# A change to a kernel

A Trainium2 kernel in raw Bass for eight cores. Each change is traced through the code before it is run; then its result is given, and at the end why.

## The inputs

From the reference program:

~~~python
D_MODEL = 1024
BATCH = 1
SEQ = 512
DEPTH = 1
HEAD_DIM = 64
ATTN_SCALE = HEAD_DIM ** -0.5
NSA_HEADS = 8
NSA_KV = 2
NSA_REP = NSA_HEADS // NSA_KV
NSA_WIDTH = NSA_HEADS * HEAD_DIM
CMP_LEN = 32
CMP_STRIDE = 16
CMP_HIDDEN = 256
SEL_LEN = 64
SEL_TOPN = 8
NSA_WINDOW = 512
SWA_HEADS = 8
SWA_KV = 2
SWA_REP = SWA_HEADS // SWA_KV
SWA_WIDTH = SWA_HEADS * HEAD_DIM
SWA_WINDOW = 128
Q_BLOCK = 128
D_FF = 2816
FFN_RES = 0.5
RMS_EPS = 1e-6
NEG_INF = -1e30
SEL_BONUS = 1e4
IN_SIZES = (NSA_WIDTH, 2 * NSA_KV * HEAD_DIM, 2 * NSA_KV * HEAD_DIM, 2 * NSA_KV * HEAD_DIM,
            3 * NSA_HEADS, SWA_WIDTH, 2 * SWA_KV * HEAD_DIM, 2 * D_MODEL)
IN_WIDTH = NSA_WIDTH + 6 * NSA_KV * HEAD_DIM + 3 * NSA_HEADS + SWA_WIDTH + 2 * SWA_KV * HEAD_DIM + 2 * D_MODEL
kernel_name = "hybrid_nsa_swa_sink_macaron_adaln"
_drawn_inputs = setup_inputs
def setup_inputs(seed: int = 0) -> dict:
    key = jax.random.key(seed)
    ks = jax.random.split(key, 25)
    L, D = DEPTH, D_MODEL
    def nrm(k, shape, scale):
        return jax.random.normal(k, shape, jnp.float32) * scale
    return {
        "x": nrm(ks[0], (BATCH, SEQ, D), 1.0),
        "c": nrm(ks[1], (BATCH, D), 1.0),
        "w_ada": nrm(ks[2], (L, D, 9 * D), D ** -0.5),
        "b_ada": nrm(ks[3], (L, 9 * D), 0.01),
        "g_ffn1": 1.0 + nrm(ks[4], (L, D), 0.02),
        "w1_gate": nrm(ks[5], (L, D, D_FF), D ** -0.5),
        "w1_up": nrm(ks[6], (L, D, D_FF), D ** -0.5),
        "w1_down": nrm(ks[7], (L, D_FF, D), D_FF ** -0.5),
        "g_mix": 1.0 + nrm(ks[8], (L, D), 0.02),
        "w_in": nrm(ks[9], (L, D, IN_WIDTH), D ** -0.5),
        "cmp_pos_k": nrm(ks[10], (L, CMP_LEN, HEAD_DIM), 0.1),
        "cmp_w1_k": nrm(ks[11], (L, CMP_LEN, HEAD_DIM, CMP_HIDDEN), (CMP_LEN * HEAD_DIM) ** -0.5),
        "cmp_w2_k": nrm(ks[12], (L, CMP_HIDDEN, HEAD_DIM), CMP_HIDDEN ** -0.5),
        "cmp_pos_v": nrm(ks[13], (L, CMP_LEN, HEAD_DIM), 0.1),
        "cmp_w1_v": nrm(ks[14], (L, CMP_LEN, HEAD_DIM, CMP_HIDDEN), (CMP_LEN * HEAD_DIM) ** -0.5),
        "cmp_w2_v": nrm(ks[15], (L, CMP_HIDDEN, HEAD_DIM), CMP_HIDDEN ** -0.5),
        "sinks": nrm(ks[16], (L, SWA_KV, SWA_REP), 1.0),
        "w_up_a": nrm(ks[17], (L, NSA_WIDTH, D), NSA_WIDTH ** -0.5),
        "w_up_b": nrm(ks[18], (L, SWA_WIDTH, D), SWA_WIDTH ** -0.5),
        "w_out": nrm(ks[19], (L, D, D), D ** -0.5),
        "g_ffn2": 1.0 + nrm(ks[20], (L, D), 0.02),
        "w2_gate": nrm(ks[21], (L, D, D_FF), D ** -0.5),
        "w2_up": nrm(ks[22], (L, D, D_FF), D ** -0.5),
        "w2_down": nrm(ks[23], (L, D_FF, D), D_FF ** -0.5),
        "g_final": 1.0 + nrm(ks[24], (D,), 0.02),
    }
def setup_inputs(seed=0):
    import zlib
    import numpy as np
    out = dict(_drawn_inputs(seed))
    spreads = {}
    factors = {'b_ada': 4.536,
     'g_ffn1': 6.8,
     'g_mix': 7.871,
     'cmp_pos_k': 8.0,
     'cmp_pos_v': 33.032,
     'g_ffn2': 7.691,
     'g_final': 8.091,
     'sinks': 8.0}
    for name, (base, spread) in spreads.items():
        noise = np.random.default_rng([zlib.crc32(name.encode()), seed]).standard_normal(out[name].shape)
        drawn = base * np.exp(spread * noise) if base else spread * noise
        out[name] = __import__('jax').numpy.asarray(drawn.astype(out[name].dtype))
    for name, factor in factors.items():
        out[name] = (out[name] * factor).astype(out[name].dtype)
    return out
~~~

## The kernel

This version passes the check below. Parts that the changes do not touch are left out, as marked.

~~~python
import math
from contextlib import ExitStack
import numpy as np
import concourse.bass as bass
from concourse import mybir
F32 = mybir.dt.float32
F32R = mybir.dt.float32r
I32 = mybir.dt.int32
ALU = mybir.AluOpType
ACT = mybir.ActivationFunctionType
AX = mybir.AxisListType
CORES = 8
P = 128
D = 1024
DT = D // P
T = 512
QT = T // P
# ... lines 18 to 20 left out
FT = FF // P
GROUPS = FT // 2
DH = 64
HEADS = 8
# ... lines 25 to 27 left out
CMP_LEN, CMP_STRIDE = 32, 16
NCB = T // CMP_STRIDE
# ... lines 30 to 36 left out
HALF = D // 2
X_TILES = 2
HT = T // 2
V_G, V_SLOPE, V_SINK, V_FLAG = 72, 104, 108, 112
V_END = 113
B_ALL, B_SWA, B_CMP = 0, T, T + 2 * P
# ... lines 43 to 51 stand in the diff
CHUNKS = -(-FF // CH)
chunk_width = lambda c: min(CH, FF - c * CH)
SLOT = 2048
# ... lines 55 to 64 left out
STREAM = Q + [n for both in zip(CW1["k"], CW1["v"]) for n in both] + GM[0] + GM[1] + UP[0] + UP[1] + OUT + GU[0]
# ... lines 66 to 77 left out
def counter():
    n = [0]
    def step(by=1):
# ... lines 81 to 83 left out
def split_terms(hi_a, lo_a, hi_b, lo_b):
    return ((hi_a, hi_b), (lo_a, hi_b), (hi_a, lo_b))
def allocate(nc, ctx):
# ... lines 87 to 89 left out
    def at(name, shape, dt, kb):
        return nc.alloc_sbuf_tensor_at(name, shape, dt, offset=base + int(kb * 1024))
# ... lines 92 to 96 left out
    k.at, k.sem = at, sem
    k.bank = [ctx.enter_context(nc.psum_tensor(f"bank{i}", [P, 512], F32)) for i in range(8)]
    k.hT = at("hT", [P, DT, T], F32, 0)
    k.uh = at("u_hi", [P, DT, T], F32R, 16)
    k.ul = at("u_lo", [P, DT, T], F32R, 32)
    k.vec = at("vec", [P, V_END], F32, 48)
    k.mod_raw = at("mod_raw", [P, 72], F32, 48.5)
    k.mod = at("mod", [P, 72], F32, 48.875)
    k.gain = at("gain", [P, 3, DT], F32, 49.25)
    k.gate = at("gate", [P, 3, DT], F32, 49.375)
    k.stat = at("stat", [P, 4, QT], F32, 49.5)
    k.rstd = at("rstd", [P, QT], F32, 49.5625)
    k.ones = at("ones", [P, 1], F32, 49.625)
    k.half = at("minus_half_mean", [P, 1], F32, 50.125)
    k.warm = at("table_warmer", [P, 1], F32, 49.6875)
# ... lines 112 to 117 left out
    k.idF = at("identF", [P, P], F32, 50.5)
    k.cw2 = at("cmp_w2", [P, 2, 2, DH], F32, 51)
    k.cpos = at("cmp_pos", [P, 2, CMP_LEN // 2], F32, 52)
    k.wgn = at("w_nsa_gates", [P, DT, 3 * HEADS], F32, 52.25)
    k.tab = at("distance_tables", [P, B_END], F32, 53.25)
    def parts(name, shape, raw_kb, hi_kb):
# ... lines 124 to 131 stand in the diff
    k.sil = at("f1_sil", [P, 2, T], F32, 122)
# ... lines 133 to 139 stand in the diff
    k.vraw = at("v_w_raw", [P, DT, 3 * P], F32, 170)
    k.vlo = at("v_w_lo", [P, DT, 3 * P], F32R, 170)
# ... lines 142 to 148 stand in the diff
            "kb": at("kT_sliding", [P, 2 * P], F32, 4)}
    k.v = at("values", [P, QT, 3, P], F32, 5)
    k.blk = at("cmp_blocks", [P, 2, CMP_LEN // 2, KV, NCB], F32, 142)
# ... lines 152 to 166 left out
    k.sq = at("own_squares", [P, DT, OWN], F32, 16)
    k.xn = at("own_xn", [P, DT, OWN], F32, 18)
# ... lines 169 to 176 left out
def norm_buffers(k, n, sq, total, xn, u32, ss, bc):
    s, at = Record(), k.at
    s.sq = at(f"sq{n}", [P, 4, T], F32, sq)
    s.sum = at(f"sq_sum{n}", [P, T], F32, total)
    s.xn = [at(f"xn{n}_{j}", [P, T], F32, kb) for j, kb in enumerate(xn)]
    s.u32 = [at(f"u32_{n}_{j}", [P, T], F32, kb) for j, kb in enumerate(u32)]
    s.s_sq, s.s_sum, s.s_sqmm, s.s_chain = (k.sem(f"n{n}_{x}") for x in ("sq", "sum", "sqmm", "chain"))
    s.s_rstd, s.s_bc, s.s_xn = (k.sem(f"n{n}_{x}") for x in ("rstd", "bc", "xn"))
    s.s_uh, s.s_u32, s.s_ul = (k.sem(f"n{n}_{x}") for x in ("uh", "u32", "ul"))
    s.ss, s.bc = [k.bank[i] for i in ss], [k.bank[i] for i in bc]
    return s
def tokens_of(half):
    return slice(0, T) if half is None else slice(half * HT, (half + 1) * HT)
def norm_scalar_square(k, s, act, t, half=None):
    if t >= 4:
        act.wait_ge(s.s_sum, (half or 0) * (DT - 2) + max(1, t - 4))
    cols = tokens_of(half)
    k.nc.scalar.activation(s.sq[:, t % 4, cols], k.hT[:, t, cols], ACT.Square).then_inc(s.s_sq, 1)
def norm_sum(k, s, eng, builder, t, half=None):
    eng.wait_ge(s.s_sq, (half or 0) * DT + t + 1)
    if t > 1 or half:
        eng.wait_ge(s.s_sum, (half or 0) * (DT - 2) + t - 1)
    cols = tokens_of(half)
    builder.tensor_tensor(s.sum[:, cols], s.sq[:, 0, cols] if t == 1 else s.sum[:, cols], s.sq[:, t % 4, cols],
                          ALU.add).then_inc(s.s_sum, 1)
def norm_tensor_sums(k, s, pe, half=None):
    cols, h = tokens_of(half), half or 0
    for first, squares in ((True, s.sum[:, cols]), (False, s.sq[:, (DT - 1) % 4, cols])):
# ... lines 205 to 212 left out
def norm_tensor_broadcast(k, s, pe, half=None):
    cols, h = tokens_of(half), half or 0
    pe.wait_ge(s.s_rstd, h + 1)
    for q in range((cols.stop - cols.start) // P):
        rstd = k.rstd[:, cols.start // P + q:cols.start // P + q + 1]
        mm = k.nc.tensor.matmul(s.bc[h][:, q * P:(q + 1) * P], rstd.to_broadcast([P, P]), k.idF[:, :],
                                start=True, stop=True)
    mm.then_inc(s.s_bc, 1)
def vector_rsqrt(k, dve, chain, total, rstd, done, before=0):
    parts, cols = rstd.shape
    v, i, half, y = (k.stat[0:parts, j, 0:cols] for j in range(4))
    V = k.nc.vector
# ... lines 225 to 235 left out
    for step in range(3):
# ... lines 237 to 245 left out
def norm_xn(k, s, eng, builder, rms, t, half=None):
    if t >= 3:
        eng.wait_ge(s.s_u32, (half or 0) * DT + t - 2)
    cols = tokens_of(half)
    builder.tensor_tensor(s.xn[t % 3][:, cols], k.hT[:, t, cols], rms, ALU.mult).then_inc(s.s_xn, 1)
def norm_low(k, s, eng, builder, t, half=None):
    eng.wait_ge(s.s_u32, (half or 0) * DT + t + 1)
    cols = tokens_of(half)
    builder.tensor_tensor(k.ul[:, t, cols], s.u32[t % 3][:, cols], k.uh[:, t, cols].bitcast(F32), ALU.subtract)\
        .then_inc(s.s_ul, 1)
def norm_scalar_modulate(k, s, act, A, B, t, half=None):
    cols, h = tokens_of(half), half or 0
    act.wait_ge(s.s_xn, h * DT + t + 1)
    k.nc.scalar.activation(k.uh[:, t, cols], s.xn[t % 3][:, cols], ACT.Identity, bias=B[:, t:t + 1],
                           scale=A[:, t:t + 1]).then_inc(s.s_uh, 1)
    if t >= 3:
        act.wait_ge(s.s_ul, h * DT + t - 2)
    k.nc.scalar.activation(s.u32[t % 3][:, cols], s.xn[t % 3][:, cols], ACT.Identity, bias=B[:, t:t + 1],
                           scale=A[:, t:t + 1]).then_inc(s.s_u32, 1)
def split_hi(k, act, hi, raw, done):
    k.nc.scalar.activation(hi, raw, ACT.Copy).then_inc(done, 1)
def split_lo(builder, lo, raw, hi, done):
    builder.tensor_tensor(lo, raw, hi.bitcast(F32), ALU.subtract).then_inc(done, 1)
def build(nc, a):
    with ExitStack() as ctx:
# ... lines 271 to 282 stand in the diff
        s_gate, s_up, s_sil = pair("gate"), pair("up"), pair("silu")
        s_hid, s_hid_hi, s_hid_lo = pair("hid"), pair("hid_hi"), pair("hid_lo")
        s_raw_dn = pair("dn_in")
        s_dn_hi, s_dn_lo, s_dn_mm, s_bank = S("f1_dn_hi"), S("f1_dn_lo"), S("f1_down"), S("f1_down_bank_free")
        s_kv_in, s_k_hi, s_k_lo, s_v_hi, s_v_lo = S("kv_w_in"), S("k_w_hi"), S("k_w_lo"), S("v_w_hi"), S("v_w_lo")
        s_slot = [S(f"slot_in{j}") for j in range(SLOTS)]
        s_used = S("slot_used")
        s_k, s_k_out, s_v, s_v_out = S("k_projected"), S("k_copied"), S("v_projected"), S("v_copied")
# ... lines 291 to 325 left out
            pe.wait_ge(s_slot[PLACE[i]], 16 * loads)
        GLAST = GROUPS - 1
# ... lines 328 to 348 stand in the diff
                order.append((b, p))
                turned[b, p] = len(order)
# ... lines 351 to 359 left out
        def scores_bank(b, p):
# ... lines 361 to 364 left out
            return bank[g if b == "kb" else 2 + g][:, pr * w:(pr + 1) * w]
        with nc.Block() as block:
# ... lines 367 to 421 stand in the diff
                    if g == 2:
# ... lines 423 to 429 stand in the diff
                    elif g == 4:
# ... lines 431 to 438 stand in the diff
                        sp.wait_ge(s_used, FREED_BY[i])
                    elif j == 0:
                        sp.wait_ge(s_up[1], GROUPS)
                    elif j == 2:
                        sp.wait_ge(s_dn_mm, DT * GLAST)
# ... lines 444 to 452 left out
                    elif j == 12:
                        sp.wait_ge(s_k, KTS)
                        sp.wait_ge(s_v, QT)
                    sp.dma_start(k.slot[j][:, :], a.stream[i]).then_inc(s_slot[j], 16)
                sp.wait_ge(s_h3, 3)
                sp.dma_start(a.out.rearrange("(t p) n -> p t n", p=P), k.out[:, :, :]).then_inc(s_store, 16)
                sp.wait_ge(s_store, 16)
# ... lines 460 to 475 stand in the diff
                    norm_sum(k, n2, pool, G, t, 1)
                pool.wait_ge(s_bank, DT * GROUPS + DT)
                G.tensor_copy(k.ho[:, :, :], k.hT[:, :, OWN0:T]).then_inc(s_ho, 1)
                for t in range(DT):
                    pool.wait_ge(n2.s_u32, DT + t + 1)
                    G.tensor_copy(k.uo[:, t], n2.u32[t % 3][:, OWN0:T]).then_inc(s_uo, 1)
                wide = lambda x: x.unsqueeze(2).to_broadcast([P, DT, OWN])
                pool.wait_ge(s_h2, 2)
                G.tensor_tensor(k.hg[:, :, :], k.ho[:, :, :], wide(k.gain[:, 2]), ALU.mult).then_inc(n3.s_u, 1)
                pool.wait_ge(s_h3, 2)
                G.tensor_tensor(k.hg[:, :, :], k.ho[:, :, :], wide(k.vec[:, V_G + 3 * DT:V_G + 4 * DT]), ALU.mult)\
                    .then_inc(n4.s_u, 1)
            @block.scalar
# ... lines 489 to 506 stand in the diff
                        act.wait_ge(s_raw_dn[s], (g + 1) * 16)
                        split_hi(k, act, hi[:, s], raw[:, s], s_dn_hi)
                def silu(g, s):
                    act.wait_ge(s_gate[s], g + 1)
                    if g >= 1:
                        act.wait_ge(s_hid[s], g)
                    A.activation(k.sil[:, s], gu_bank(g, s, 0)[:, :], ACT.Silu).then_inc(s_sil[s], 1)
# ... lines 514 to 545 stand in the diff
                act.wait_ge(s_ada_used, len(ADA_ORDER))
                split_hi(k, act, k.vhi[:, :, :], k.vraw[:, :, :], s_v_hi)
                def square2(half, t):
                    act.wait_ge(s_bank, DT * (GLAST + half) + t + 1)
# ... lines 550 to 621 left out
                exps("kb")
# ... lines 623 to 643 left out
                def own_squares(o, h_done):
                    for h in range(2):
                        act.wait_ge(h_done, h + 1)
                        tiles = slice(h * QT, (h + 1) * QT)
# ... lines 648 to 650 left out
                for c in range(CHUNKS):
# ... lines 652 to 658 left out
                    A.activation(k.hidT2[:, c % 2, 0:n].rearrange("p f i -> p (f i)"), bank[4 + c % 2][:, 0:n * OWN],
                                 ACT.Copy).then_inc(s_hT2_out, 1)
                rows_out(STREAM[-1], s_d2_out)
                own_squares(n4, s_h3)
            @block.vector
# ... lines 664 to 689 stand in the diff
                def hidden(g, s):
                    dve.wait_ge(s_sil[s], g + 1)
                    dve.wait_ge(s_up[s], g + 1)
                    V.tensor_tensor(k.hid[:, s], k.sil[:, s], gu_bank(g, s, 1)[:, :], ALU.mult)\
                        .then_inc(s_hid[s], 1)
                def hidden_lo(g, s):
                    dve.wait_ge(s_hid_hi[s], g + 1)
                    x = g % 2 * 2 + s
                    V.tensor_tensor(k.hidl[:, x], k.hid[:, s], k.hidh[:, x].bitcast(F32), ALU.subtract)\
                        .then_inc(s_hid_lo[s], 1)
                def add_down(g, m):
                    dve.wait_ge(s_dn_mm, g * DT + m + 1)
# ... lines 702 to 758 stand in the diff
                            dve.wait_ge(s_k_hi, i + 1)
                            split_lo(V, k.klo[:, i], k.kraw[:, i], k.khi[:, i], s_k_lo)
                        dve.wait_ge(s_ada_used, len(ADA_ORDER))
                        V.tensor_tensor(k.mod[:, 3 * DT:], k.mod_raw[:, 3 * DT:], k.vec[:, 3 * DT:9 * DT], ALU.add)\
                            .then_inc(s_mod, 1)
                        dve.wait_ge(s_mod, 3)
# ... lines 765 to 915 left out
                for h in range(2):
                    tiles = slice(h * QT, (h + 1) * QT)
# ... lines 918 to 933 left out
            def _(pe):
                M = nc.tensor.matmul
                def gate_up(g, s, kts, parts=(0, 1)):
                    _, hi, lo = gu_parts(g, s)
                    for part in parts:
                        out = gu_bank(g, s, part)[:, :]
                        for kt in kts:
                            for j, (w, x) in enumerate(split_terms(hi[:, part, kt], lo[:, part, kt],
                                                                   k.uh[:, kt], k.ul[:, kt])):
                                mm = M(out, w, x, start=(kt == 0 and j == 0), stop=(kt == DT - 1 and j == 2))
# ... lines 944 to 958 stand in the diff
                            for j, (l, r) in enumerate(split_terms(hi[:, s, w], lo[:, s, w], k.hidh[:, x], k.hidl[:, x])):
                                mm = M(bank[4 + m % 4][:, :], l, r, start=(s == 0 and j == 0), stop=(s == 1 and j == 2))
                        mm.then_inc(s_dn_mm, 1)
                def down_last(half, m):
                    _, hi, lo = k.dn_last
# ... lines 964 to 970 left out
                    elif u >= len(LAST_BANKS):
                        pe.wait_ge(s_bank, GLAST * DT + u - len(LAST_BANKS) + 1)
                    for s in range(2):
                        x = GLAST % 2 * 2 + s
                        for j, (l, r) in enumerate(split_terms(hi[:, s, w], lo[:, s, w], k.hidh[:, x, cols],
                                                               k.hidl[:, x, cols])):
# ... lines 977 to 1004 stand in the diff
                for m in range(DT):
                    if m == 2:
# ... lines 1007 to 1043 left out
                def both_halves(out, x, w, n, first, last):
                    for h in range(2):
                        mm = M(out[h * OWN:(h + 1) * OWN, 0:n], x, w[:, h * n:(h + 1) * n], start=first, stop=last,
                               skip_group_check=True)
# ... lines 1048 to 1247 left out
    return np.concatenate([every, slide, cmp_], axis=1).astype(np.float32), (t >= CMP_LEN - 1).astype(np.float32)
def kernel(**inputs):
# ... lines 1250 to 1254 left out
    at = {"qn": 0, "kc": 512, "vc": 640, "ks": 768, "vs": 896, "kw": 1024, "vw": 1152, "gn": 1280, "qs": 1304,
          "kb": 1816, "vb": 1944, "ga": 2072, "gb": 2072 + D}
    tiles = lambda w: w.reshape(-1, P, w.shape[-1])
    part = lambda name, n: w_in[:, at[name]:at[name] + n]
# ... lines 1259 to 1267 left out
    put(Q, tiles(np.concatenate([part("qn", HEADS * DH)[:, head_order], part("qs", HEADS * DH)[:, head_order]],
                                axis=1)))
# ... lines 1270 to 1277 left out
    gate_order = (np.arange(2)[:, None, None] * 3 + np.arange(3)[None, :, None]
                  + np.arange(PAIRS)[None, None, :] * 6).reshape(-1)
    by_output = lambda w: w.reshape(DT, P, FT, P).transpose(2, 1, 0, 3)
# ... lines 1281 to 1287 stand in the diff
        wgn=tiles(part("gn", 3 * HEADS)[:, gate_order]).transpose(1, 0, 2),
        cw2=np.stack([x[n][0].reshape(2, P, DH).transpose(1, 0, 2) for n in ("cmp_w2_k", "cmp_w2_v")], axis=1),
        cpos=np.stack([x[n][0].reshape(CMP_LEN // 2, P).T for n in ("cmp_pos_k", "cmp_pos_v")], axis=1),
        stream=np.stack([blocks[n] for n in STREAM]), ident=np.eye(P, dtype=np.float32))
    shared = {n: np.ascontiguousarray(v) for n, v in shared.items()}
    vec = [cols(x["b_ada"][0])] + [cols(x[n].reshape(D)) for n in ("g_ffn1", "g_mix", "g_ffn2", "g_final")]
    vec += [halves(np.asarray(SLOPES, np.float32)), halves(x["sinks"].reshape(HEADS))]
    cores = []
# ... lines 1296 to 1309 stand in the diff
    r = run(nc, [{f"in_{n}": v for n, v in core.items()} for core in cores], core_ids=list(range(CORES)))
    return np.concatenate([np.ascontiguousarray(r.results[core]["out_T"].T) for core in range(CORES)], axis=0)[None]
~~~

## The check

Each version is built for the chip and then run in the instruction-level simulator with its race detector on. The run must end, and the outputs must be finite and agree with the reference within bounds. A version can fail by a data race, a semaphore race, a deadlock, NaN or inf, wrong values, a read of memory that it has not written, or a refusal by the build. The simulator fills memory that was never written with NaN and refuses most reads of bytes that still belong to an earlier tile.

## Change 1, to the kernel above

~~~diff
--- before.py
+++ after.py
@@ -43,9 +43,14 @@
 B_END = B_CMP + NCB
 ADA_ORDER = [c * DT + t for t in range(DT) for c in (0, 1)] + list(range(2 * DT, 9 * DT))
 ADA_RING = 4
-ADA_FIRST = 16
-ADA_EXTRA = 8
+ADA_EXTRA = 4
+ADA_BUFS = ADA_RING + ADA_EXTRA
+ADA_GATE = 3 * DT
 ADA_PER_GROUP = 6
+FIRST = 4
+FIRST_W = FIRST * 2 * P
+SLICES = 5
+WARM = 12
 K_TILES = ["kc", "vc", "ks", "kw", "kb"]
 KTS = len(K_TILES)
 CH = 512
@@ -124,8 +129,9 @@
         return (at(f"f1_raw_{name}", shape, F32, raw_kb), at(f"f1_hi_{name}", shape, F32R, hi_kb),
                 at(f"f1_lo_{name}", shape, F32R, raw_kb))
     k.gu = parts("gu", [P, 2, 2, DT, P], 58, 74)
-    k.gu_early = [parts(f"gu_early{s}", [P, 2, DT, P], kb, kb + 8) for s, kb in enumerate((150, 182))]
+    k.first = parts("first", [P, SLICES, FIRST, 2, P], 150, 170)
     k.dn = parts("dn", [P, 2, D], 90, 98)
+    k.dn_early = parts("dn_early", [P, 2, D], 150, 158)
     k.dn_last = parts("dn_last", [P, 2, D], 58, 66)
     k.hidh = at("f1_hid_hi", [P, 4, T], F32R, 106)
     k.hidl = at("f1_hid_lo", [P, 4, T], F32R, 114)
@@ -133,7 +139,9 @@
     k.hid = at("f1_hid", [P, 2, T], F32, 126)
     k.ada = at("ada_ring", [P, ADA_RING, D], F32, 130)
     k.cbc = at("c_broadcast", [P, D], F32, 146)
-    k.ada_extra = [at(f"ada_extra{j}", [P, D], F32, kb) for j, kb in enumerate((166, 170, 174, 178, 118, 122, 126, 198))]
+    k.ada_extra = [at(f"ada_extra{j}", [P, D], F32, kb) for j, kb in enumerate((190, 194, 198, 202))]
+    k.c_row = at("c_row", [1, D], F32, 112)
+    k.ones_row = at("ones_row", [1, P], F32, 116)
     k.kraw = at("k_w_raw", [P, KTS, DT, P], F32, 150)
     k.klo = at("k_w_lo", [P, KTS, DT, P], F32R, 150)
     k.khi = at("k_w_hi", [P, KTS, DT, P], F32R, 182)
@@ -142,7 +150,8 @@
     k.vhi = at("v_w_hi", [P, DT, 3 * P], F32R, 130)
     k.uo = at("u_own", [P, DT, OWN], F32, 202)
     k.ho = at("h_own", [P, DT, OWN], F32, 204)
-    k.norm1 = norm_buffers(k, 1, sq=90, total=98, xn=(106, 108, 110), u32=(112, 114, 116), ss=(4,), bc=(5,))
+    k.sq1 = at("sq1", [P, 4, T], F32, 90)
+    k.y1 = [at(f"y1_{j}", [P, T], F32, kb) for j, kb in enumerate((106, 108, 110))]
     k.rms1 = at("rms1_broadcast", [P, T], F32, 100)
     k.norm2 = norm_buffers(k, 2, sq=142, total=122, xn=(124, 126, 128), u32=(110, 112, 118), ss=(2, 6), bc=(3, 7))
     k.kT = {"ks": at("kT_selected", [P, T], F32, 0), "kw": at("kT_window", [P, T], F32, 2),
@@ -271,12 +280,18 @@
         k = allocate(nc, ctx)
         S = k.sem
         bank = k.bank
-        n1, n2 = k.norm1, k.norm2
+        n2 = k.norm2
         s_vec, s_c, s_consts, s_idf, s_ones = S("vec_in"), S("c_in"), S("consts_in"), S("identity_in"), S("ones_set")
         s_x = [S(f"x_in{part}") for part in range(DT // X_TILES)]
         s_csil = S("c_silu")
-        s_ada_raw = [S(f"ada_in{j}") for j in range(ADA_RING + ADA_EXTRA)]
+        s_ada_raw = [S(f"ada_in{j}") for j in range(ADA_BUFS)]
         s_ada_used, s_rms1 = S("ada_used"), S("rms1_copied")
+        s_c_spread = S("c_spread")
+        s_sq1, s_ss1, s_chain1, s_rstd1, s_bc1 = (S(f"n1_{x}") for x in ("sq", "sums", "chain", "rstd", "bc"))
+        s_y1, s_uh1, s_ul1 = (S(f"n1_{x}") for x in ("y", "uh", "ul"))
+        s_slice_in = [S(f"first_in{j}") for j in range(SLICES)]
+        s_slice_hi, s_slice_lo, s_step = S("first_hi"), S("first_lo"), S("first_step")
+        bank_ss1, bank_bc1 = bank[7], bank[6]
         s_mod1, s_mod = S("mod1_ready"), S("mod_ready")
         pair = lambda name: [S(f"f1_{name}{s}") for s in range(2)]
         s_raw_gu, s_gu_hi, s_gu_lo = pair("gu_in"), pair("gu_hi"), pair("gu_lo")
@@ -328,21 +343,19 @@
         row_halves = [slice(h * HALF // 2, (h + 1) * HALF // 2) for h in range(2)]
         LAST_BANKS = (4, 5, 6, 7, 0, 1)
         V_BANK = (2, 3, 7, 5)
-        early = ADA_FIRST + 4
-        ada_of_group = [[early], list(range(early + 1, 3 * DT))]
-        ada_of_group += [list(range(i, i + ADA_PER_GROUP)) for i in range(3 * DT, len(ADA_ORDER), ADA_PER_GROUP)]
+        ada_of_group = [[], [], list(range(ADA_GATE, ADA_GATE + ADA_PER_GROUP))]
+        ada_of_group += [list(range(i, i + ADA_PER_GROUP))
+                         for i in range(ADA_GATE + ADA_PER_GROUP, len(ADA_ORDER), ADA_PER_GROUP)]
         ada_of_group += [[] for _ in range(GROUPS - len(ada_of_group))]
-        def ada_buffer(i):
-            first = ADA_RING + ADA_EXTRA
-            j = i if i < first else (i - first) % ADA_RING
-            return j, 1 + (i - first) // ADA_RING if i >= first else 0
         def ada_weights(i):
-            j, _ = ada_buffer(i)
+            j = i % ADA_BUFS
             return k.ada[:, j] if j < ADA_RING else k.ada_extra[j - ADA_RING][:, :]
         def gu_parts(g, s):
-            return [x[:, :] for x in k.gu_early[s]] if g == 1 else [x[:, s] for x in k.gu]
+            return [x[:, s] for x in k.gu]
+        def dn_parts(g):
+            return k.dn_last if g == GLAST else k.dn_early if g == 1 else k.dn
         def gu_bank(g, s, part):
-            return bank[6 + part if (g, s) == (1, 0) else part * 2 + s]
+            return bank[(4 if g == 1 else 0) + part * 2 + s]
         turned, order = {}, []
         for b in BR:
             for p in range(PAIRS):
@@ -367,55 +380,53 @@
             @block.sync
             def _(sp):
                 def load_ada(i):
-                    j, before = ada_buffer(i)
-                    if before:
-                        last = max(x for x in range(i) if ada_buffer(x)[0] == j)
-                        sp.wait_ge(s_ada_used, last + 1)
-                    sp.dma_start(ada_weights(i), a.w_ada[ADA_ORDER[i]]).then_inc(s_ada_raw[j], 16)
+                    if i >= ADA_BUFS:
+                        sp.wait_ge(s_ada_used, i - ADA_BUFS + 1)
+                    sp.dma_start(ada_weights(i), a.w_ada[ADA_ORDER[i]]).then_inc(s_ada_raw[i % ADA_BUFS], 16)
+                def load_slice(kt):
+                    if kt >= SLICES:
+                        sp.wait_ge(s_step, kt - SLICES + 1)
+                    sp.dma_start(k.first[0][:, kt % SLICES].rearrange("p f c n -> p (f c n)"), a.gu_first[kt])\
+                        .then_inc(s_slice_in[kt % SLICES], 16)
                 def load_gu(g, s):
-                    if g == 1:
-                        sp.wait_ge(s_gu_lo[s], 1)
-                    elif g == 2:
-                        sp.wait_ge(s_up[s], 1)
-                        sp.wait_ge(s_gu_lo[s], 2)
-                    elif g >= 1:
+                    if g >= 3:
                         sp.wait_ge(s_up[s], g)
-                    sp.dma_start(gu_parts(g, s)[0], a.gu1[g * 2 + s]).then_inc(s_raw_gu[s], 16)
+                    sp.dma_start(gu_parts(g, s)[0], a.gu1[g * 2 + s - FIRST]).then_inc(s_raw_gu[s], 16)
                 def load_dn(g):
-                    last = g == GLAST
-                    if last:
+                    if g == GLAST:
                         sp.wait_ge(s_up[0], GROUPS)
                         sp.wait_ge(s_dn_hi, 2 * g)
-                    elif g >= 1:
+                    elif g == 0:
+                        sp.wait_ge(s_ss1, DT)
+                    elif g == 1:
+                        sp.wait_ge(s_up[1], 2)
+                    elif g == 2:
+                        sp.wait_ge(s_dn_mm, DT)
+                    else:
                         sp.wait_ge(s_dn_mm, DT * g)
                     for s in range(2):
-                        sp.dma_start((k.dn_last if last else k.dn)[0][:, s], a.dn1[g * 2 + s])\
-                            .then_inc(s_raw_dn[s], 16)
-                sp.dma_start(k.vec[:, :], a.vec).then_inc(s_vec, 16)
-                xT = a.xT.rearrange("(t p) n -> p t n", p=P)
+                        sp.dma_start(dn_parts(g)[0][:, s], a.dn1[g * 2 + s]).then_inc(s_raw_dn[s], 16)
+                sp.dma_start(k.c_row[:, :], a.c).then_inc(s_c, 16)
                 for part in range(DT // X_TILES):
                     tiles = slice(part * X_TILES, (part + 1) * X_TILES)
-                    sp.dma_start(k.hT[:, tiles], xT[:, tiles]).then_inc(s_x[part], 16)
-                sp.dma_start(k.cbc[:, :], a.c.to_broadcast([P, D])).then_inc(s_c, 16)
-                load_gu(0, 0)
-                load_ada(0)
-                load_ada(1)
-                load_gu(0, 1)
-                for i in range(2, ADA_FIRST):
-                    if i == 6:
-                        load_gu(1, 0)
+                    sp.dma_start(k.hT[:, tiles], a.xT[:, tiles]).then_inc(s_x[part], 16)
+                sp.dma_start(k.vec[:, :], a.vec).then_inc(s_vec, 16)
+                for kt in range(DT):
+                    load_ada(2 * kt)
+                    load_ada(2 * kt + 1)
+                    load_slice(kt)
+                load_gu(2, 0)
+                load_gu(2, 1)
+                load_dn(0)
+                for i in range(2 * DT, ADA_GATE):
                     load_ada(i)
-                load_gu(1, 1)
-                for i in range(ADA_FIRST, 3 * DT):
-                    if i == ADA_FIRST + 4:
-                        load_dn(0)
-                    load_ada(i)
-                load_gu(2, 0)
-                for g in range(GROUPS):
-                    pieces = [i + ADA_RING for i in ada_of_group[g] if 3 * DT <= i + ADA_RING < len(ADA_ORDER)]
+                load_dn(1)
+                for g in range(2, GROUPS):
+                    first = ADA_GATE if g == 2 else ADA_GATE + ADA_BUFS + (g - 3) * ADA_PER_GROUP
+                    pieces = [i for i in range(first, ADA_GATE + ADA_BUFS + (g - 2) * ADA_PER_GROUP) if i < len(ADA_ORDER)]
                     for i in pieces[:3]:
                         load_ada(i)
-                    if 2 <= g < GLAST:
+                    if g < GLAST:
                         load_gu(g + 1, 0)
                     for i in pieces[3:]:
                         load_ada(i)
@@ -423,7 +434,7 @@
                         for dst, src in ((k.cw2[:, :, :, :], a.cw2), (k.cpos[:, :, :], a.cpos),
                                          (k.wgn[:, :, :], a.wgn), (k.tab[:, :], a.tab)):
                             sp.dma_start(dst, src).then_inc(s_consts, 16)
-                    if 1 <= g < GLAST:
+                    if g < GLAST:
                         load_gu(g + 1, 1)
                     if g == 3:
                         sp.dma_start(k.kraw[:, 0:2], a.wk[:, 0:2]).then_inc(s_kv_in, 16)
@@ -431,8 +442,7 @@
                         sp.dma_start(k.kraw[:, 2:], a.wk[:, 2:]).then_inc(s_kv_in, 16)
                     elif g == 5:
                         sp.dma_start(k.vraw[:, :, :], a.wv).then_inc(s_kv_in, 16)
-                    if g >= 1:
-                        load_dn(g)
+                    load_dn(g)
                 for i, name in enumerate(STREAM):
                     j = PLACE[i]
                     if FREED_BY[i]:
@@ -460,16 +470,8 @@
             @block.gpsimd
             def _(pool):
                 G = nc.gpsimd
+                G.memset(k.ones_row[:, :], 1.0).then_inc(s_ones, 1)
                 G.memset(k.ones[:, :], 1.0).then_inc(s_ones, 1)
-                pool.wait_ge(s_gu_hi[0], 1)
-                raw, hi, lo = gu_parts(0, 0)
-                split_lo(G, lo, raw, hi, s_gu_lo[0])
-                pool.wait_ge(s_rms1, 1)
-                norm_xn(k, n1, pool, G, k.rms1[:, :], 0)
-                for t in range(DT):
-                    if t + 1 < DT:
-                        norm_xn(k, n1, pool, G, k.rms1[:, :], t + 1)
-                    norm_low(k, n1, pool, G, t)
                 pool.wait_ge(s_v_hi, 1)
                 split_lo(G, k.vlo[:, :, :], k.vraw[:, :, :], k.vhi[:, :, :], s_v_lo)
                 for t in range(1, DT - 1):
@@ -489,18 +491,24 @@
             def _(act):
                 A = nc.scalar
                 act.dma_start(k.idF[:, :], a.ident).then_inc(s_idf, 16)
+                for h in range(2):
+                    act.wait_ge(s_c_spread, h + 1)
+                    A.activation(k.cbc[:, h * HALF:(h + 1) * HALF], bank[h][:, :], ACT.Silu).then_inc(s_csil, 1)
                 for t in range(DT):
                     if t % X_TILES == 0:
                         act.wait_ge(s_x[t // X_TILES], 16)
-                    norm_scalar_square(k, n1, act, t)
-                act.wait_ge(s_c, 16)
-                A.activation(k.cbc[:, :], k.cbc[:, :], ACT.Silu).then_inc(s_csil, 1)
+                    if t >= 4:
+                        act.wait_ge(s_ss1, t - 3)
+                    A.activation(k.sq1[:, t % 4], k.hT[:, t], ACT.Square).then_inc(s_sq1, 1)
+                def slice_hi(kt):
+                    act.wait_ge(s_slice_in[kt % SLICES], (kt // SLICES + 1) * 16)
+                    split_hi(k, act, k.first[1][:, kt % SLICES], k.first[0][:, kt % SLICES], s_slice_hi)
                 def gu_hi(g, s):
-                    act.wait_ge(s_raw_gu[s], (g + 1) * 16)
+                    act.wait_ge(s_raw_gu[s], (g - 1) * 16)
                     raw, hi, _ = gu_parts(g, s)
                     split_hi(k, act, hi, raw, s_gu_hi[s])
                 def dn_hi(g):
-                    raw, hi, _ = k.dn_last if g == GLAST else k.dn
+                    raw, hi, _ = dn_parts(g)
                     if g == GLAST:
                         act.wait_ge(s_up[1], GROUPS)
                     for s in range(2):
@@ -514,32 +522,46 @@
                 def hid_hi(g, s):
                     act.wait_ge(s_hid[s], g + 1)
                     A.activation(k.hidh[:, g % 2 * 2 + s], k.hid[:, s], ACT.Copy).then_inc(s_hid_hi[s], 1)
-                gu_hi(0, 0)
-                act.wait_ge(n1.s_bc, 1)
-                A.activation(k.rms1[:, :], n1.bc[0][:, :], ACT.Copy).then_inc(s_rms1, 1)
-                gu_hi(0, 1)
+                slice_hi(0)
+                act.wait_ge(s_bc1, 1)
+                A.activation(k.rms1[:, :], bank_bc1[:, :], ACT.Copy).then_inc(s_rms1, 1)
                 for t in range(DT):
-                    act.wait_ge(s_mod1, 2 * t + 2)
-                    norm_scalar_modulate(k, n1, act, k.gain[:, 0], k.mod[:, 0:DT], t)
-                    if t == 2:
-                        gu_hi(1, 0)
-                gu_hi(1, 1)
-                A.activation(k.warm[:, :], k.ones[:, :], ACT.Silu)
-                for g in range(GROUPS):
+                    act.wait_ge(s_y1, t + 1)
+                    A.activation(k.uh[:, t], k.y1[t % 3][:, :], ACT.Identity, bias=k.mod[:, t:t + 1]).then_inc(s_uh1, 1)
+                    if t + 1 < DT:
+                        slice_hi(t + 1)
+                gu_hi(2, 0)
+                silu(0, 0)
+                silu(0, 1)
+                hid_hi(0, 0)
+                silu(1, 0)
+                hid_hi(0, 1)
+                silu(1, 1)
+                hid_hi(1, 0)
+                hid_hi(1, 1)
+                gu_hi(2, 1)
+                dn_hi(0)
+                silu(2, 0)
+                dn_hi(1)
+                gu_hi(3, 0)
+                silu(2, 1)
+                act.wait_ge(s_dn_mm, DT)
+                hid_hi(2, 0)
+                hid_hi(2, 1)
+                gu_hi(3, 1)
+                for g in range(3, GROUPS):
                     silu(g, 0)
-                    if g >= 2:
-                        dn_hi(g - 1)
+                    dn_hi(g - 1)
                     hid_hi(g, 0)
                     silu(g, 1)
-                    if 1 <= g < GLAST:
+                    if g < GLAST:
                         gu_hi(g + 1, 0)
                     hid_hi(g, 1)
-                    if 1 <= g < GLAST:
+                    if g < GLAST:
                         gu_hi(g + 1, 1)
-                    if g == 0:
-                        dn_hi(0)
                     if g == GLAST - 1:
                         act.wait_ge(s_kv_in, 48)
+                        act.wait_ge(s_ada_used, len(ADA_ORDER))
                         for i in range(KTS):
                             split_hi(k, act, k.khi[:, i], k.kraw[:, i], s_k_hi)
                 dn_hi(GLAST)
@@ -664,26 +686,39 @@
             def _(dve):
                 V = nc.vector
                 def ada(i):
-                    (j, before), tile = ada_buffer(i), ADA_ORDER[i]
-                    if i == 0:
-                        dve.wait_ge(s_csil, 1)
-                    dve.wait_ge(s_ada_raw[j], 16 * (before + 1))
+                    tile = ADA_ORDER[i]
+                    dve.wait_ge(s_ada_raw[i % ADA_BUFS], 16 * (i // ADA_BUFS + 1))
                     V.scalar_tensor_tensor(ada_weights(i), ada_weights(i), 1.0, k.cbc[:, :], ALU.mult, ALU.mult,
                                            accum_out=k.mod_raw[:, tile:tile + 1]).then_inc(s_ada_used, 1)
                 def mod1(t):
                     dve.wait_ge(s_ada_used, 2 * t + 2)
-                    both = lambda x: x.rearrange("p (c n) -> p c n", c=2)[:, :, t:t + 1]
-                    V.tensor_tensor(both(k.mod[:, 0:2 * DT]), both(k.mod_raw[:, 0:2 * DT]), both(k.vec[:, 0:2 * DT]),
-                                    ALU.add).then_inc(s_mod1, 1)
-                    dve.wait_ge(s_mod1, 2 * t + 1)
-                    V.scalar_tensor_tensor(k.gain[:, 0, t:t + 1], k.mod[:, DT + t:DT + t + 1], 1.0,
-                                           k.vec[:, V_G + t:V_G + t + 1], ALU.add, ALU.mult).then_inc(s_mod1, 1)
+                    V.tensor_tensor(k.mod[:, t:t + 1], k.mod_raw[:, t:t + 1], k.vec[:, t:t + 1], ALU.add)\
+                        .then_inc(s_mod1, 1)
+                    V.scalar_tensor_tensor(k.gain[:, 0, t:t + 1], k.mod_raw[:, DT + t:DT + t + 1],
+                                           k.vec[:, V_G + t:V_G + t + 1], k.gain[:, 0, t:t + 1], ALU.mult, ALU.add)\
+                        .then_inc(s_mod1, 1)
+                def first_y(t):
+                    dve.wait_ge(s_mod1, 2 * t + 3)
+                    if t == 0:
+                        dve.wait_ge(s_bc1, 1)
+                    elif t == 1:
+                        dve.wait_ge(s_rms1, 1)
+                    V.scalar_tensor_tensor(k.y1[t % 3][:, :], k.hT[:, t], k.gain[:, 0, t:t + 1],
+                                           k.rms1[:, :] if t else bank_bc1[:, :], ALU.mult, ALU.mult).then_inc(s_y1, 1)
+                def first_low(t):
+                    dve.wait_ge(s_uh1, t + 1)
+                    V.scalar_tensor_tensor(k.ul[:, t], k.y1[t % 3][:, :], k.mod[:, t:t + 1], k.uh[:, t].bitcast(F32),
+                                           ALU.add, ALU.subtract).then_inc(s_ul1, 1)
+                def slice_lo(kt):
+                    dve.wait_ge(s_slice_hi, kt + 1)
+                    raw, hi, lo = (x[:, kt % SLICES] for x in k.first)
+                    split_lo(V, lo, raw, hi, s_slice_lo)
                 def gu_lo(g, s):
-                    dve.wait_ge(s_gu_hi[s], g + 1)
+                    dve.wait_ge(s_gu_hi[s], g - 1)
                     raw, hi, lo = gu_parts(g, s)
                     split_lo(V, lo, raw, hi, s_gu_lo[s])
                 def dn_lo(g):
-                    raw, hi, lo = k.dn_last if g == GLAST else k.dn
+                    raw, hi, lo = dn_parts(g)
                     for s in range(2):
                         dve.wait_ge(s_dn_hi, g * 2 + 1 + s)
                         split_lo(V, lo[:, s], raw[:, s], hi[:, s], s_dn_lo)
@@ -702,57 +737,72 @@
                     V.scalar_tensor_tensor(k.hT[:, m], bank[4 + m % 4][:, :], k.gate[:, 0, m:m + 1], k.hT[:, m],
                                            ALU.mult, ALU.add).then_inc(s_bank, 1)
                 dve.wait_ge(s_vec, 16)
-                for t in range(1, DT - 1):
-                    norm_sum(k, n1, dve, V, t)
-                dve.wait_ge(n1.s_sqmm, 1)
-                vector_rsqrt(k, dve, n1.s_chain, n1.ss[0][:, 0:QT], k.rstd[:, :], n1.s_rstd)
+                V.scalar_tensor_tensor(k.gain[:, 0], k.vec[:, DT:2 * DT], 1.0, k.vec[:, V_G:V_G + DT], ALU.add, ALU.mult)\
+                    .then_inc(s_mod1, 1)
+                dve.wait_ge(s_ss1, DT)
+                vector_rsqrt(k, dve, s_chain1, bank_ss1[:, 0:QT], k.rstd[:, :], s_rstd1)
+                dve.wait_ge(s_csil, 2)
+                ada(0)
+                ada(1)
+                dve.wait_ge(s_mod1, 1)
+                mod1(0)
                 for t in range(DT):
-                    ada(2 * t)
-                    ada(2 * t + 1)
-                    mod1(t)
-                    if t == 0:
-                        gu_lo(0, 1)
-                    if t == 3:
-                        gu_lo(1, 0)
-                for i in range(ADA_FIRST, early - 2):
+                    first_y(t)
+                    slice_lo(t)
+                    first_low(t)
+                    if t + 1 < DT:
+                        ada(2 * t + 2)
+                        ada(2 * t + 3)
+                        mod1(t + 1)
+                gu_lo(2, 0)
+                for g in range(2):
+                    for s in range(2):
+                        hidden(g, s)
+                        hidden_lo(g, s)
+                gu_lo(2, 1)
+                dn_lo(0)
+                for i in range(2 * DT, ADA_GATE):
                     ada(i)
-                gu_lo(1, 1)
-                for i in range(early - 2, early):
+                dve.wait_ge(s_ada_used, ADA_GATE)
+                V.tensor_tensor(k.mod[:, 2 * DT:3 * DT], k.mod_raw[:, 2 * DT:3 * DT],
+                                k.vec[:, 2 * DT:3 * DT], ALU.add).then_inc(s_mod, 1)
+                dve.wait_ge(s_mod, 1)
+                V.tensor_scalar(k.gate[:, 0], k.mod[:, 2 * DT:3 * DT], 0.5, None, ALU.mult).then_inc(s_mod, 1)
+                dve.wait_ge(s_mod, 2)
+                pieces = ada_of_group[2]
+                for i in pieces[:3]:
                     ada(i)
-                for g in range(GROUPS):
+                hidden(2, 0)
+                dn_lo(1)
+                for i in pieces[3:]:
+                    ada(i)
+                hidden(2, 1)
+                for m in range(DT):
+                    add_down(0, m)
+                hidden_lo(2, 0)
+                hidden_lo(2, 1)
+                gu_lo(3, 0)
+                for m in range(DT):
+                    add_down(1, m)
+                gu_lo(3, 1)
+                for g in range(3, GROUPS):
                     pieces = ada_of_group[g]
-                    if g >= 2:
-                        for i in pieces[:3]:
-                            ada(i)
+                    for i in pieces[:3]:
+                        ada(i)
                     hidden(g, 0)
                     hidden_lo(g, 0)
-                    if g >= 2:
-                        dn_lo(g - 1)
-                        for i in pieces[3:]:
-                            ada(i)
-                    if g == 1:
-                        for i in pieces:
-                            ada(i)
-                        dve.wait_ge(s_ada_used, 3 * DT)
-                        V.tensor_tensor(k.mod[:, 2 * DT:3 * DT], k.mod_raw[:, 2 * DT:3 * DT],
-                                        k.vec[:, 2 * DT:3 * DT], ALU.add).then_inc(s_mod, 1)
-                        dve.wait_ge(s_mod, 1)
-                        V.tensor_scalar(k.gate[:, 0], k.mod[:, 2 * DT:3 * DT], 0.5, None, ALU.mult).then_inc(s_mod, 1)
-                        dve.wait_ge(s_mod, 2)
-                    if 1 <= g < GLAST:
+                    dn_lo(g - 1)
+                    for i in pieces[3:]:
+                        ada(i)
+                    if g < GLAST:
                         gu_lo(g + 1, 0)
                     hidden(g, 1)
                     hidden_lo(g, 1)
-                    if g == 0:
-                        dn_lo(0)
-                        for i in pieces:
-                            ada(i)
                     if g == GLAST:
                         dn_lo(g)
-                    if g >= 1:
-                        for m in range(DT):
-                            add_down(g - 1, m)
-                    if 1 <= g < GLAST:
+                    for m in range(DT):
+                        add_down(g - 1, m)
+                    if g < GLAST:
                         gu_lo(g + 1, 1)
                     if g == GLAST - 1:
                         for i in range(KTS):
@@ -944,15 +994,16 @@
                         if kts[-1] == DT - 1:
                             mm.then_inc((s_gate, s_up)[part][s], 1)
                 def down(g):
-                    _, hi, lo = k.dn_last if g == GLAST else k.dn
+                    _, hi, lo = dn_parts(g)
                     pe.wait_ge(s_dn_lo, g * 2 + 2)
                     for s in range(2):
                         pe.wait_ge(s_hid_lo[s], g + 1)
                     for m in range(DT):
                         if g or m >= 4:
                             pe.wait_ge(s_bank, g * DT + m - 3)
-                        elif m == 2:
+                        elif m == 0:
                             pe.wait_ge(s_hid[0], 2)
+                            pe.wait_ge(s_hid[1], 2)
                         w = slice(m * P, (m + 1) * P)
                         for s in range(2):
                             x = g % 2 * 2 + s
@@ -977,28 +1028,51 @@
                             mm = M(bank[LAST_BANKS[u % len(LAST_BANKS)]][:, 0:HT], l, r, start=(s == 0 and j == 0),
                                    stop=(s == 1 and j == 2))
                     mm.then_inc(s_dn_mm, 1)
-                pe.wait_ge(s_ones, 1)
+                pe.wait_ge(s_ones, 2)
+                pe.wait_ge(s_c, 16)
+                for h in range(2):
+                    M(bank[h][:, :], k.ones_row[:, :], k.c_row[:, h * HALF:(h + 1) * HALF], start=True, stop=True)\
+                        .then_inc(s_c_spread, 1)
                 pe.wait_ge(s_idf, 16)
-                norm_tensor_sums(k, n1, pe)
-                norm_tensor_broadcast(k, n1, pe)
-                lag = 2
-                for step in range(DT + lag):
-                    if step < DT:
-                        pe.wait_ge(n1.s_ul, step + 1)
-                        for s in range(2):
-                            if step == 0:
-                                pe.wait_ge(s_gu_lo[s], 1)
-                            gate_up(0, s, (step,))
-                    if step >= lag:
-                        pe.wait_ge(s_gu_lo[0], 2)
-                        gate_up(1, 0, (step - lag,))
-                for g in range(1, GROUPS):
-                    for s in range(2) if g > 1 else (1,):
-                        pe.wait_ge(s_gu_lo[s], g + 1)
+                for _ in range(WARM):
+                    M(bank[3][:, 0:P], k.idF[:, :], k.idF[:, :], start=True, stop=True)
+                for t in range(DT):
+                    pe.wait_ge(s_sq1, t + 1)
+                    for q in range(QT):
+                        mm = M(bank_ss1[:, q:q + 1], k.sq1[:, t % 4, q * P:(q + 1) * P], k.ones[:, :],
+                               start=(t == 0 and q == 0), stop=(t == DT - 1), skip_group_check=True)
+                    mm.then_inc(s_ss1, 1)
+                pe.wait_ge(s_rstd1, 1)
+                for q in range(QT):
+                    mm = M(bank_bc1[:, q * P:(q + 1) * P], k.rstd[:, q:q + 1].to_broadcast([P, P]), k.idF[:, :],
+                           start=True, stop=True)
+                mm.then_inc(s_bc1, 1)
+                pe.wait_ge(s_csil, 2)
+                for kt in range(DT):
+                    pe.wait_ge(s_slice_lo, kt + 1)
+                    pe.wait_ge(s_ul1, kt + 1)
+                    if kt == 0:
+                        pe.wait_ge(s_rms1, 1)
+                    _, hi, lo = (x[:, kt % SLICES] for x in k.first)
+                    for f in range(FIRST):
+                        for part in range(2):
+                            out = gu_bank(f // 2, f % 2, part)[:, :]
+                            for j, (w, x) in enumerate(split_terms(hi[:, f, part], lo[:, f, part], k.uh[:, kt],
+                                                                   k.ul[:, kt])):
+                                mm = M(out, w, x, start=(kt == 0 and j == 0), stop=(kt == DT - 1 and j == 2))
+                            if kt == DT - 1:
+                                mm.then_inc((s_gate, s_up)[part][f % 2], 1)
+                    if kt < DT - 1:
+                        mm.then_inc(s_step, 1)
+                for g in range(2, GROUPS):
+                    for s in range(2):
+                        pe.wait_ge(s_gu_lo[s], g - 1)
                         pe.wait_ge(s_sil[s], g)
                         gate_up(g, s, range(DT), (0,))
                         pe.wait_ge(s_hid[s], g)
                         gate_up(g, s, range(DT), (1,))
+                    if g == 2:
+                        down(0)
                     down(g - 1)
                 for m in range(DT):
                     down_last(0, m)
@@ -1281,7 +1355,9 @@
     halves = lambda v: np.repeat(v.reshape(PAIRS, 2).T, OWN, axis=0)
     shared = dict(
         c=x["c"], w_ada=x["w_ada"][0].T.reshape(9 * DT, P, D),
-        gu1=np.stack([by_output(x["w1_gate"][0]), by_output(x["w1_up"][0])], axis=2),
+        gu_first=np.stack([tiles(x[n][0][:, :FIRST * P]).reshape(DT, P, FIRST, P) for n in ("w1_gate", "w1_up")],
+                          axis=3).reshape(DT, P, FIRST_W),
+        gu1=np.stack([by_output(x["w1_gate"][0]), by_output(x["w1_up"][0])], axis=2)[FIRST:],
         dn1=x["w1_down"][0].reshape(FT, P, D),
         wk=np.stack([tiles(part(n, P)).transpose(1, 0, 2) for n in K_TILES], axis=1),
         wv=tiles(np.concatenate([part(n, P) for n in ("vs", "vw", "vb")], axis=1)).transpose(1, 0, 2),
@@ -1296,14 +1372,14 @@
     for core in range(CORES):
         table, flag = _tables(core)
         rolled = np.roll(x["x"][0], -OWN * (core + 1), axis=0)
-        cores.append(dict(shared, xT=np.ascontiguousarray(rolled.T), tab=table,
+        cores.append(dict(shared, xT=np.ascontiguousarray(rolled.T.reshape(DT, P, T).transpose(1, 0, 2)), tab=table,
                           vec=np.ascontiguousarray(np.concatenate(vec + [flag], axis=1))))
     nc = bacc.Bacc("TRN2", target_bir_lowering=False, num_devices=CORES)
     dram = {n: nc.dram_tensor(f"in_{n}", v.shape, mybir.dt.from_np(v.dtype), kind="ExternalInput").ap()
             for n, v in cores[0].items()}
     a = Record()
-    (a.c, a.w_ada, a.gu1, a.dn1, a.wk, a.wv, a.wgn, a.cw2, a.cpos, a.stream, a.ident, a.xT, a.tab,
-     a.vec) = (dram[n] for n in ("c", "w_ada", "gu1", "dn1", "wk", "wv", "wgn", "cw2", "cpos", "stream",
+    (a.c, a.w_ada, a.gu_first, a.gu1, a.dn1, a.wk, a.wv, a.wgn, a.cw2, a.cpos, a.stream, a.ident, a.xT, a.tab,
+     a.vec) = (dram[n] for n in ("c", "w_ada", "gu_first", "gu1", "dn1", "wk", "wv", "wgn", "cw2", "cpos", "stream",
                                  "ident", "xT", "tab", "vec"))
     a.out = nc.dram_tensor("out_T", (D, OWN), F32, kind="ExternalOutput").ap()
     build(nc, a)
~~~

### Trace

1. The diff, in order.
 - Constants: `ADA_BUFS` = 8 and `ADA_GATE` = 24, with `FIRST` = 4, `SLICES` = 5, `WARM` = 12.
 - SBUF: `first` raw/lo at 150, hi at 170; `dn_early` at 150/158; `ada_extra` at 190 to 202; `c_row` at 112, `ones_row` at 116; `sq1` at 90; `y1` at 106, 108, 110.
 - Semaphores: new `s_c_spread`, `s_*1`, `s_slice_in`, `s_slice_hi`, `s_slice_lo`, `s_step`. PSUM: banks 7 and 6 hold the first norm; group 1 uses banks 4 to 7.
 - SP: a new load order, `load_dn(1)` into `dn_early`. GpSimd: the first-norm work goes, `ones_row` is set.
 - ACT, DVE, PE: groups 0 and 1 run together over `kt`, then group 2 with `down(0)` and `down(1)`, then a loop from 3. Host: `gu_first`, `gu1` cut by four, `xT` relaid.

2. Space. `first` is 5*4*2*128*4 = 20480 B, so 150 to 170 and 170 to 190. The last `ada_extra` ends at 206, where `ho` (204 plus 2 KiB) already ended. No overlap with `first`.

3. Who writes `c_row` and `ones_row` before PE reads? `pe.wait_ge(s_ones, 2)` covers both memsets and `pe.wait_ge(s_c, 16)` the row. K = 1, N = 512 fits one bank. ACT waits `s_c_spread` 1, then 2, reading bank 0 while PE writes bank 1. DVE waits `s_csil` 2. Closed.

4. First-norm sums. Only t=0, q=0 starts, which clears the bank's bits. Columns 1 to 3 then overwrite, and later trips add, as the Trainium skill's PSUM page states. ACT at t=4 waits `s_ss1` 1 before reusing `sq1` slot 0; at t=7 it waits 4. `load_dn(0)` at 90 waits `s_ss1` 8. Good.

5. Modulation counts. The opening gain instruction makes `s_mod1` 1, and `mod1(0)` makes 3; `first_y(0)` waits 3. At t=7 the wait is 17 = 1 + 16. The gain is raw*g + (b+1)*g, which equals (1+scale)*g. `first_y(3)` reuses `y1[0]` after `first_low(0)` waited `s_uh1` 1. Values agree.

6. Slices. `load_slice(5)` waits `s_step` 1, `load_slice(7)` waits 3. Step 0 needs only slice 0 and ada 0 and 1, already issued. `load_ada(12)` waits `s_ada_used` 5, `load_ada(15)` waits 8. PE increments seven times and the largest wait is 3. No cycle.

7. Bank 6: do ACT and DVE read it together? ACT does `act.wait_ge(s_bc1, 1)` and copies `bank_bc1`. DVE in `first_y(0)` waits `s_mod1` 3 and `s_bc1` 1, then reads the same bank as its second operand; `s_rms1` is waited only at t=1. Nothing orders the two reads. The PSUM page counts two readers of one bank and quadrant as a collision. The printed code does not show whether the check reports two reads, so this stays possible. PE's overwrite at kt=0 is held by `s_ul1` 1 and `s_rms1` 1.

8. PE counts. At kt=7, f=0 and 2 raise `s_gate[0]` and `s_up[0]` to 2, and f=1 and 3 do the same for index 1. For g=2, `s_gu_lo` wait is 1 and `s_sil` wait is 2; at g=3, 2 and 3. These match the loads, which begin at g=2 with `(g - 1) * 16`. `down(0)` writes banks 4 to 7 after `s_hid[0]` and `s_hid[1]` reach 2, so `silu` and `hidden` of group 1 are finished there.

9. Progress at g=2. SP issues ada 24 to 26, then waits `s_up[0]` 3, produced by `gate_up(2, 0)`. DVE consumes 24 to 26, then `hidden(2, 0)`, `dn_lo(1)`, ada 27 to 29, `hidden(2, 1)`, `add_down(0, m)`. `down(0)` at m=4 waits `s_bank` 1, given by that loop. ACT waits `s_dn_mm` 8 before `hid_hi(2, 0)`, which protects `hidh` slot 0. For the next group `add_down(1, m)` precedes `hidden(3, 0)`. No deadlock appears.

10. Reuse of 150 to 166. `load_dn(1)` waits `s_up[1]` 2, the last matmul of the slices. `kraw[:, 0:2]` at g=3 comes after `load_gu(4, 1)` waited `s_up[1]` 4, beyond `down(1)`. `khi` over `ada_extra` has the added `act.wait_ge(s_ada_used, len(ADA_ORDER))`. Memory is clean here.

11. Do `load_dn(0)` and `load_dn(1)` share a completion semaphore while both can be in flight? `sp.dma_start(dn_parts(g)[0][:, s], ...).then_inc(s_raw_dn[s], 16)` serves both. ACT's `dn_hi(0)` waits `s_raw_dn[s]` 16, and `dn_hi(1)` waits 32. SP between the two loads waits only `s_ada_used` up to 16 (ada 16 to 23) and `s_up[1]` 2. Could either imply that `load_dn(0)` has landed? `s_up[1]` 2 depends on slices, `uh` and `ul`; ada 0 to 15 depends on the ada loads and `c`, and through DVE's queue on slices and `uh`. None depends on `s_raw_dn`, `s_dn_hi` or `s_dn_lo`.

12. Can queue order close step 11? The DMA page of the Trainium skill says completion is not FIFO per issuing engine, and that with two DMAs in flight on one semaphore the later one's early increments can fill the earlier one's count. So the wait for 16 can be met by a mixture while `dn` raw is incomplete. The removed code shows the guard once present elsewhere: `if g == 1: sp.wait_ge(s_gu_lo[s], 1)`, although group 1 then had its own buffer. Before the change `load_dn(1)` waited `s_dn_mm` 8, which followed consumption of dn 0. That wait is gone.

13. The neighbours: `load_dn(2)` waits `s_dn_mm` 8. Reaching 8 needs `s_bank` 4, hence DVE past `dn_lo(1)`, so load 1 has been consumed. `load_gu(3, s)` waits `s_up[s]` 3, past load 2. Ada buffer i waits for consumption of i-8. Slice slot reuse waits `s_step`. Only the pair dn 0 / dn 1 stays open.

14. Host: `gu_first` is (8, 128, 1024), matching slice order f, part, column; `gu1` starts at block 4 and is indexed g*2+s-4. `xT` is (P, DT, T). Correct.

15. Weighing: the unordered pair on `s_raw_dn` holds on every schedule as a missing order. The paired bank 6 reads come earlier but depend on how read against read is judged. Arithmetic and progress look sound. The forecast is a semaphore race on the wait for `s_raw_dn[s]` 16.

Verdict before the run: it fails with a semaphore race (chance of passing: 21 in 100).

### Result

The version failed with a data race.

~~~text
PsumBankConflict: PSUM bank conflict (core 0): DVE READ(bank6) and the earlier Activation READ(bank6) both use PSUM bank 6, partitions 0-31, and nothing orders them: the earlier instruction is Activation instruction #13 and engine DVE is only synchronized with Activation instructions through #11.
Prior Instruction I-581 : ACT Activation wait:S[n1_bc]>=1 out=[dt.float32@rms1_broadcast_112_set:[[512, 128], [1, 512]]] in=[dt.float32@bank6_set:[[512, 128], [1, 512]], 0, 1, 0] func=ActivationFunctionType.Copy  update:S[rms1_copied]++1
Current Instruction I-1123 : DVE TensorScalarPtr wait:S[n1_bc]>=1 out=[dt.float32@y1_0_109_set:[[512, 128], [1, 512]]] in=[dt.float32@hT_49_set:[[4096, 128], [1, 512]], dt.float32@gain_55_set:[[24, 128], [1, 1]], dt.float32@bank6_set:[[512, 128], [1, 512]]] op0=AluOpType.mult reverse0=False op1=AluOpType.mult reverse1=False apply_transpose=False is_tensor_scalar_addr=False is_scalar_tensor_tensor=True is_tensor_tensor_scan=False negate_second_output=False  update:S[n1_y]++1
~~~

## Trying a fix

Step 7 found it: Activation #13 (I-581) and DVE I-1123 both read bank 6 after `n1_bc` 1, unordered. `first_y(0)` must wait for `s_rms1` and can then read `k.rms1`. The open pair of step 11 is mended too: `load_dn(1)` waits for `s_dn_hi` 2.

~~~diff
--- before.py
+++ after.py
@@ -401,4 +401,5 @@
                     elif g == 1:
                         sp.wait_ge(s_up[1], 2)
+                        sp.wait_ge(s_dn_hi, 2)
                     elif g == 2:
                         sp.wait_ge(s_dn_mm, DT)
@@ -701,9 +702,7 @@
                     dve.wait_ge(s_mod1, 2 * t + 3)
                     if t == 0:
-                        dve.wait_ge(s_bc1, 1)
-                    elif t == 1:
                         dve.wait_ge(s_rms1, 1)
                     V.scalar_tensor_tensor(k.y1[t % 3][:, :], k.hT[:, t], k.gain[:, 0, t:t + 1],
-                                           k.rms1[:, :] if t else bank_bc1[:, :], ALU.mult, ALU.mult).then_inc(s_y1, 1)
+                                           k.rms1[:, :], ALU.mult, ALU.mult).then_inc(s_y1, 1)
                 def first_low(t):
                     dve.wait_ge(s_uh1, t + 1)
~~~

DVE no longer reads bank 6, so only the ACT copy does, and PE still waits for `s_rms1` before it overwrites the bank. `s_dn_hi` 2 follows both waits for 16 on `s_raw_dn`. ACT reaches `dn_hi(0)` with loads that SP issued before `load_dn(1)`, so the new wait closes no cycle. The values stay the same. The remaining risk is another hidden order fault in the rewritten schedule or in left-out lines. Chance of passing: 80 in 100.

The patched version passed the check.

The pass confirms that the patch cures the bank 6 fault. The `s_dn_hi` wait was not tested alone, and the patched version was not run on a chip. DVE gives up its direct read of the broadcast. `load_dn(1)` and later SP loads now wait until ACT has made the hi parts of group 0's down weights. "DVE no longer reads bank 6" holds only for the broadcast: `hidden(1, 0)` reads `gu_bank(1, 0, 1)`, which is bank 6.

## Why change 1 failed

The rule is in the message and in the Trainium skill's PSUM page: two engines may not use one bank and quadrant at once, reads against reads included. Before the change ACT's copy was the only read of the broadcast in PSUM, and GpSimd took `k.rms1` from SBUF after `s_rms1`.

A chip would be exposed too: the page measures ScalarE-read against VectorE-read as raising `PSUM_COLLISION` on 20 of 20 executes with overlapping streams, mostly with wrong data.

The trace in hindsight. Step 7 wrote "Nothing orders the two reads", then left the pair "possible" because the printed code does not show whether the check reports two reads. The result shows that it does, and the PSUM page already counted reads against reads. Step 15 ranked the pair second, although the order is missing on every schedule and both reads come before any `dn` load is consumed. Step 7's comparison of the waits, with the page's rule, was ground enough to rank it first.

The second fault, in steps 11 to 13, stands as reasoned but was not seen in a run: the failing run stopped at bank 6, and the patched version orders both pairs. There `s_dn_hi` 2 comes only after ACT's waits for 16 on both `s_raw_dn` semaphores, so the increments of `load_dn(1)` are ordered after those waits.

To carry over. When a change lets a second engine read a PSUM bank in a quadrant that another engine also reads, check that a chain of waits orders the two reads against each other, since a shared wait on the producer does not. Rank such a pair by when it is met, as firmly as a write conflict.
